# A change to a kernel

A Trainium2 kernel in raw Bass. Each change is traced through the code before it is run; then its result is given, and at the end why.

## The inputs

From the reference program:

~~~python
D_MODEL = 1024
BATCH = 1
SEQ = 512
DEPTH = 2
DEC_BATCH = 8
DEC_SEQ = 8
PAST_LEN = 4096
PAGE_SIZE = 128
D_PLE = 256
D_FF = 2816
D_HALF = D_MODEL // 2
H_A = 4
DK_A = D_HALF // H_A
DV_A = D_HALF // H_A
H_B = 4
DK_B = D_HALF // 2 // H_B
DV_B = D_HALF // H_B
GLA_RANK = 16
GLA_GATE_NORM = 16.0
H_C = 4
DK_C = D_MODEL // H_C
DV_C = 2 * D_MODEL // H_C
ROPE_THETA = 10000.0
CHUNK = 64
EPS = 1e-6
N_AB_LAYERS = (DEPTH + 1) // 2
N_RET_LAYERS = DEPTH // 2
AB_SIZES = (H_A * DK_A, H_A * DK_A, H_A * DV_A, H_A * DV_A,
            H_B * DK_B, H_B * DK_B, H_B * DV_B, GLA_RANK, H_B * DV_B)
RET_SIZES = (H_C * DK_C, H_C * DK_C, H_C * DV_C, H_C * DV_C)
kernel_name = "hgrn2_gla_retnet_macaron_step"
F32 = jnp.float32
_drawn_inputs = setup_inputs
def setup_inputs(seed: int = 0) -> dict:
    key = jax.random.key(seed)
    ks = iter(jax.random.split(key, 40))
    def nrm(shape, scale):
        return jax.random.normal(next(ks), shape, F32) * scale
    def gain(shape):
        return 1.0 + nrm(shape, 0.02)
    d_ab_in = sum(AB_SIZES)
    d_ret_in = sum(RET_SIZES)
    return {
        "x_prompt": nrm((BATCH, SEQ, D_MODEL), 1.0),
        "x_sample": nrm((DEC_BATCH, DEC_SEQ, D_MODEL), 1.0),
        "state_hgrn": nrm((N_AB_LAYERS, DEC_BATCH, H_A, DK_A, DV_A), 0.5),
        "state_gla": nrm((N_AB_LAYERS, DEC_BATCH, H_B, DK_B, DV_B), 0.5),
        "state_ret": nrm((N_RET_LAYERS, DEC_BATCH, H_C, DK_C, DV_C), 0.5),
        "p_prompt": nrm((DEPTH, BATCH, SEQ, D_PLE), 1.0),
        "p_sample": nrm((DEPTH, DEC_BATCH, DEC_SEQ, D_PLE), 1.0),
        "norm_ffn1": gain((DEPTH, D_MODEL)),
        "ffn1_w_in": nrm((DEPTH, D_MODEL, 2 * D_FF), D_MODEL ** -0.5),
        "ffn1_w_out": nrm((DEPTH, D_FF, D_MODEL), D_FF ** -0.5),
        "norm_mix": gain((DEPTH, D_MODEL)),
        "ab_w_in": nrm((N_AB_LAYERS, D_MODEL, d_ab_in), D_MODEL ** -0.5),
        "ab_w_gk2": nrm((N_AB_LAYERS, GLA_RANK, H_B * DK_B), GLA_RANK ** -0.5),
        "ab_b_gk": nrm((N_AB_LAYERS, H_B * DK_B), 0.1),
        "hgrn_lb_logits": nrm((N_AB_LAYERS + 1, H_A * DK_A), 0.5),
        "ab_gn_hgrn": gain((N_AB_LAYERS, DV_A)),
        "ab_gn_gla": gain((N_AB_LAYERS, DV_B)),
        "ab_w_out": nrm((N_AB_LAYERS, H_A * DV_A + H_B * DV_B, D_MODEL), D_MODEL ** -0.5),
        "ret_w_in": nrm((N_RET_LAYERS, D_MODEL, d_ret_in), D_MODEL ** -0.5),
        "ret_gn": gain((N_RET_LAYERS, DV_C)),
        "ret_w_out": nrm((N_RET_LAYERS, H_C * DV_C, D_MODEL), (H_C * DV_C) ** -0.5),
        "norm_ffn2": gain((DEPTH, D_MODEL)),
        "ffn2_w_in": nrm((DEPTH, D_MODEL, 2 * D_FF), D_MODEL ** -0.5),
        "ffn2_w_out": nrm((DEPTH, D_FF, D_MODEL), D_FF ** -0.5),
        "norm_ple": gain((DEPTH, D_MODEL)),
        "ple_w_gate": nrm((DEPTH, D_MODEL, D_MODEL), D_MODEL ** -0.5),
        "ple_w_proj": nrm((DEPTH, D_PLE, D_MODEL), D_PLE ** -0.5),
        "norm_final": gain((D_MODEL,)),
    }
def setup_inputs(seed=0):
    import zlib
    import numpy as np
    out = dict(_drawn_inputs(seed))
    spreads = {}
    factors = {'norm_ffn1': 3.616,
     'ab_gn_hgrn': 20.274,
     'ab_gn_gla': 20.114,
     'ret_gn': 61.032,
     'norm_ffn2': 5.853,
     'norm_ple': 64.0,
     'norm_final': 9.657}
    for name, (base, spread) in spreads.items():
        noise = np.random.default_rng([zlib.crc32(name.encode()), seed]).standard_normal(out[name].shape)
        drawn = base * np.exp(spread * noise) if base else spread * noise
        out[name] = __import__('jax').numpy.asarray(drawn.astype(out[name].dtype))
    for name, factor in factors.items():
        out[name] = (out[name] * factor).astype(out[name].dtype)
    return out
~~~

## The kernel

This version passes the check below. Parts that the changes do not touch are left out, as marked.

~~~python
import numpy as np
import concourse.bass as bass
import concourse.mybir as mybir
F32 = mybir.dt.float32
F32R = mybir.dt.float32r
I32 = mybir.dt.int32
ALU = mybir.AluOpType
ACT = mybir.ActivationFunctionType
P = 128
D = 1024
NB = D // P
TP, TS = 512, 64
T = TP + TS
TH = T // 2
NBAT, LS = 8, 8
DFF = 2816
# ... lines 17 to 22 stand in the diff
PAST = 4096
CT = TP + TS + TS + CH + 1 + 1
NORMS = ("norm_ffn1", "norm_mix", "norm_ffn2", "norm_ple")
N_FFN = sum(2 * j + NB for j in FF_PARTS)
N_HGRN, N_GLA, N_RET = 4, 6, 16
N_PIECES = 4 * N_FFN + H * N_HGRN + 1 + 2 * N_GLA + NB + H * N_RET + 2 * (NB + 2)
def early(eng, n):
    return n if isinstance(n, int) else eng.to_reg(n)
class Lin:
    def __init__(self, c, k=0, i=None, start=0):
        if i is None or isinstance(i, int):
            c, k = c + k * (i or 0), 0
        self.c, self.k, self.i, self.start = c, k, i, start
    def __add__(self, n):
        return Lin(self.c + n, self.k, self.i, self.start)
    def div(self, d):
        assert self.k % d == 0
        return Lin(self.c // d, self.k // d, self.i, self.start)
    def mod(self, d):
        assert self.k % d == 0
        return self.c % d
    def lowest(self):
        return self.c + self.k * self.start
    def value(self):
        return self.c if not self.k else self.i * self.k + self.c
FROM_ONE = ("taken0", "taken1", "o_done", "oss", "orms", "ot", "omixl", "kl", "turned_out", "gated", "silu",
            "hid_low", "rkv", "rmix", "rnew", "ratt", "rturned_out")
def count(name, n):
    n = n if isinstance(n, Lin) else Lin(n)
    assert n.lowest() >= 0 and (not n.k or n.lowest() > 0 or name in FROM_ONE), name
    return (n + 1 if name in FROM_ONE else n).value()
def two(ap):
    return ap.rearrange("p (a b) -> p a b", a=2)
def build(nc, d, out):
    at = [16512]
    def sb(name, cols, dt=F32, where=None):
        n = int(np.prod(cols)) * 4
        if where is None:
            where = at[0]
            at[0] = (where + n + 31) // 32 * 32
        return nc.alloc_sbuf_tensor_at(name, [P] + list(cols), dt, offset=where)
    x = sb("x", [NB, T])
    xh = sb("xh", [NB, T], F32R)
    xl = sb("xl", [NB, T], F32R)
    raw = sb("raw", [NRAW, D])
    wh = sb("wh", [2, D], F32R)
# ... lines 69 to 74 stand in the diff
    ident = sb("ident", [P])
    ones = sb("ones", [P])
    small = sb("small", [64])
    gnormA = small[:, 0:1]
# ... lines 79 to 82 left out
    batch_of = small[:, 16:24]
# ... lines 84 to 89 left out
    free = at[0]
# ... lines 91 to 94 left out
    at[0] = free
# ... lines 96 to 101 left out
    at[0] = free
# ... lines 103 to 119 left out
    S0 = sb("S0", [NBAT, P])
    Sn = sb("Sn", [NBAT, P])
    vm = sb("vm", [2, NBAT, P])
    masks = sb("masks", [NLEV, P], I32)
# ... lines 124 to 126 left out
    hout = [go[:, :], qz[:, :]]
    hsq = [sq[:, 1, :], kz[:, :]]
    gk2 = sq[0:16, 0, 0:2 * P]
    at[0] = free
# ... lines 131 to 137 stand in the diff
    rvt = sb("rvt", [CH + 1, 4 * P])
# ... lines 139 to 150 stand in the diff
    Ds = ctab[0:TS, TP:TP + TS]
    qdec = ctab[:, TP + TS:TP + 2 * TS]
# ... lines 153 to 158 stand in the diff
    ps = nc.alloc_psum_tensor("ps", [P, 8, 512], F32)
    sems = {}
    def S(name):
        if name not in sems:
            sems[name] = nc.alloc_semaphore(name)
        return sems[name]
# ... lines 165 to 205 left out
    def _(sp):
# ... lines 207 to 216 left out
        def piece(k, i):
            n = Lin(NRAW + k, NRAW, i)
            sp.wait_ge(S("lo_made"), count("lo_made", n + (1 - NRAW)))
            sp.dma_start(raw[:, k % NRAW, :], d["w"][n.value()]).then_inc(S(f"landed{k % NRAW}"), 16)
# ... lines 221 to 231 left out
    def _(pe):
# ... lines 233 to 275 left out
        def gated_group(ns, n, u, i, pair, previous_norm, following=True):
            G = lambda name, k: group_count(name, ns, i, pair, k)
            rows = [slice(0, P)] if ns == 1 else [slice(0, 64), slice(64, P)]
            def scores(lev):
# ... lines 280 to 301 left out
                for s in range(ns):
                    j = lev * ns + s
                    bank = 4 + j % 2
# ... lines 305 to 318 left out
            def free_turn():
                reached = early(pe, count("turned_out", G("turned_out", turn[0])))
# ... lines 321 to 355 left out
            def outputs(s):
                if s:
                    pe.wait_ge(S("orms"), count("orms", G("orms", s)))
                else:
                    pe.wait_ge(S("qu"), count("qu", G("qu", 8)))
                    pe.wait_ge(S("S0_in"), count("S0_in", G("S0_in", 16)))
                for c in range(CH):
                    t = slice(c * P, (c + 1) * P)
                    last = nc.tensor.matmul(ps[:, 4, t], lhsT=vt[:, s, c, :], rhs=att[:, s, t],
                                            start=True, stop=(c == 0))
                    if c:
                        last = nc.tensor.matmul(ps[:, 4, t], lhsT=St[rows[s], c - 1, :], rhs=qu[rows[s], 0, t],
                                                start=False, stop=True)
                last = nc.tensor.matmul(ps[:, 5, 0:TS], lhsT=vt[0:TS, s, CH, :], rhs=att[0:TS, s, TP:T],
                                        start=True, stop=True, skip_group_check=True)
                if s:
                    last.then_inc(S("own_tokens"), 1)
                    pe.wait_ge(S("own_tokens"), count("own_tokens", pair + 1))
                for b in range(NBAT):
                    t = slice(LS * b, LS * b + LS)
                    last = nc.tensor.matmul(ps[:, 5, t], lhsT=S0[rows[s], b, :],
                                            rhs=qu[rows[s], 0, TP + LS * b:TP + LS * b + LS],
                                            start=False, stop=True, skip_group_check=True)
                last.then_inc(S("o_done"), 1)
            v = lambda s, prompt: (lambda: turn_v(s, u + s, prompt))
            if ns == 1:
                between = {
# ... lines 383 to 389 left out
            else:
                between = {
# ... lines 392 to 423 left out
        def retention_head(n, u, i, before_last=False, last_head=False):
            R = lambda k, per: Lin(k, per, i)
            def turn_k(kk):
                pe.wait_ge(S("rturned_out"), count("rturned_out", R(kk, 6)))
# ... lines 428 to 432 left out
                nc.tensor.transpose(ps[0:TS, 6, 0:P], rk[:, kk, TP:T], ident[:, :]).then_inc(S("rturned"), 1)
            def turn_v(vb):
                pe.wait_ge(S(f"taken{(u + vb).mod(2)}"), count(f"taken{(u + vb).mod(2)}", (u + vb).div(2) + 1))
                pe.wait_ge(S("rturned_out"), count("rturned_out", R(2 + vb, 6)))
# ... lines 437 to 439 left out
            def scores(j):
                if j >= 2 and j < 4:
                    pe.wait_ge(S("ratt"), count("ratt", R(j - 1, 5)))
                if j == 4:
                    pe.wait_ge(S("rturned_out"), count("rturned_out", R(6, 6)))
                for kk in range(2):
                    if j < 4:
                        last = nc.tensor.matmul(ps[:, 4 + j % 2, 0:TP - P * j], lhsT=rk[:, kk, P * j:P * j + P],
                                                rhs=rq[:, kk, P * j:TP], start=(kk == 0), stop=(kk == 1))
                    else:
                        last = nc.tensor.matmul(ps[0:TS, 6, 0:TS], lhsT=rk[:, kk, TP:T], rhs=rq[:, kk, TP:T],
                                                start=(kk == 0), stop=(kk == 1))
                last.then_inc(S("rscores"), 1)
            def outputs(vb):
                if vb >= 2:
                    pe.wait_ge(S("ro_out"), count("ro_out", R(vb - 1, 5)))
                else:
                    pe.wait_ge(S("rturned_out"), count("rturned_out", R(3 + vb, 6)))
                    pe.wait_ge(S("ratt"), count("ratt", R(4, 5)))
                for j in range(CH):
                    last = nc.tensor.matmul(ps[:, 4 + vb % 2, P * j:TP], lhsT=rvt[:, j, vb * P:(vb + 1) * P],
                                            rhs=ratt[:, RAT[j]:RAT[j] + TP - P * j],
                                            start=(j == 0), stop=True, skip_group_check=True)
                last.then_inc(S("ro_done"), 1)
            def prompt_state(kk):
                pe.wait_ge(S("ro_out"), count("ro_out", R(3 + kk, 5)))
                for j in range(CH):
# ... lines 467 to 501 stand in the diff
                last.then_inc(S("rmean"), 1)
            def variance():
                pe.wait_ge(S("rcent"), count("rcent", R(4, 4)))
# ... lines 505 to 508 left out
                last.then_inc(S("rvar"), 1)
            between = {
                (0, 2): [lambda: turn_k(0)], (0, 3): [lambda: scores(0)], (1, 0): [lambda: turn_k(1)],
                (1, 1): [lambda: scores(1)], (1, 3): [lambda: turn_v(0)],
# ... lines 513 to 528 stand in the diff
                    for step in between.get((k, q), ()):
                        step()
                return run
# ... lines 532 to 538 stand in the diff
        def projection(n, u, ready=None, between={}):
            for m in range(NB):
                wait = lambda k: pe.wait_ge(S("rmixl"), count("rmixl", ready(k)))
# ... lines 542 to 549 stand in the diff
                    norm_sum(norm)
            unit(n, u, xin, NB, before=lambda k: pe.wait_ge(S("xl_made"), count("xl_made", NB * norm + k + 1)),
                 between=between)
        pe.wait_ge(S("ones"), count("ones", 1))
        for ph_ in phases:
            n, u, norm = Lin(ph_["n"]), Lin(ph_["u"]), ph_["norm"]
            if ph_["kind"] == "ffn":
# ... lines 557 to 560 left out
                for part, J in enumerate(FF_PARTS):
# ... lines 562 to 612 left out
    def _(act):
        def split(n, used):
            if n.c >= N_PIECES:
                return
            r = n.mod(NRAW)
            act.wait_ge(S(f"landed{r}"), count(f"landed{r}", Lin(16 * (n.c // NRAW + 1), 16 * n.k // NRAW, n.i)))
            act.wait_ge(S("unit"), count("unit", used))
            nc.scalar.activation(wh[:, n.mod(2), :], raw[:, r, :], ACT.Copy).then_inc(S("hi_made"), 1)
# ... lines 621 to 636 left out
        def gated_group(ns, n, u, i, pair, previous, following):
            G = lambda name, k: group_count(name, ns, i, pair, k)
            rounds = [0]
            def turn_out(dst, prompt):
                rounds[0] += 1
                act.wait_ge(S("turned"), count("turned", G("turned", rounds[0])))
                if prompt:
                    src = ps[:, 7, :].rearrange("p (c k) -> p c k", c=CH)
                    nc.scalar.activation(dst[:, 0:CH, :], src, ACT.Copy).then_inc(S("turned_out"), 1)
                else:
                    nc.scalar.activation(dst[0:TS, CH, :], ps[0:TS, 7, 0:P], ACT.Copy).then_inc(S("turned_out"), 1)
            def step(k):
                split(n + (k + 2), u + (k + 1))
# ... lines 650 to 729 left out
        def heads_high(ns, i, pair, s, heads=None):
            G = lambda name, k: group_count(name, ns, i, pair, k)
            for r in heads or range(ns):
# ... lines 733 to 735 left out
                nc.scalar.activation(dst, hout[r], ACT.Copy).then_inc(S("omixh"), 1)
        def retention_head(n, u, i, before_last=False, last_head=False):
            R = lambda k, per: Lin(k, per, i)
            o = 8 if last_head else 12
            def step(k):
                split(n + (k + 2), u + (k + 1 if k < o else o + 2 * (k - o + 1)))
            def turned_v(vb):
# ... lines 743 to 745 left out
                nc.scalar.activation(rvt[0:TS, CH, vb * P:(vb + 1) * P], ps[0:TS, 6, 0:P], ACT.Copy)\
                    .then_inc(S("rturned_out"), 1)
            def silu(gb):
                act.wait_ge(S(f"taken{(u + 4 + gb).mod(2)}"),
                            count(f"taken{(u + 4 + gb).mod(2)}", (u + 4 + gb).div(2) + 1))
                nc.scalar.activation(rg[:, gb, :], rv[:, gb % 2, :], ACT.Silu).then_inc(S("rgate"), 1)
            def output(vb):
                act.wait_ge(S("ro_done"), count("ro_done", R(vb + 1, 5)))
                nc.scalar.activation(ro[:, vb, 0:TP], ps[:, 4 + vb % 2, :], ACT.Copy).then_inc(S("ro_out"), 1)
            act.wait_ge(S("ctab_in"), count("ctab_in", R(16, 16)))
            for kk in range(2):
                if kk:
                    step(0)
                act.wait_ge(S("rturned"), count("rturned", R(1 + kk, 6)))
                for c in range(CH):
                    nc.scalar.activation(kd[:, c, kk * P:(kk + 1) * P], ps[:, 7, c * P:(c + 1) * P], ACT.Copy,
                                         scale=kdec[:, c:c + 1])
                nc.scalar.activation(kd[0:TS, CH, kk * P:(kk + 1) * P], ps[0:TS, 6, 0:P], ACT.Copy, scale=kdecs)\
                    .then_inc(S("rturned_out"), 1)
            step(1)
            turned_v(0)
# ... lines 767 to 775 stand in the diff
            output(3)
            step(5)
            silu(1)
            for kk in range(2):
                act.wait_ge(S("rstate"), count("rstate", R(kk + 1, 2)))
# ... lines 781 to 800 stand in the diff
            if last_head:
                step(10)
                step(11)
            for vb in range(4):
                act.wait_ge(S("rmix"), count("rmix", R(vb + 1, 4)))
                nc.scalar.activation(hid[0][:, vb, :], ro[:, vb, :], ACT.Copy).then_inc(S("rmixh"), 1)
            if not last_head:
                step(10)
                step(11)
                for k in range(12, 12 if before_last else 16):
                    step(k)
# ... lines 812 to 819 left out
        for ph_ in phases:
# ... lines 821 to 824 left out
            if ph_["kind"] == "ffn":
                j0 = ph_["j"]
                for part, J in enumerate(FF_PARTS):
                    with act.Fori(0, J // 2) as i:
                        for k in range(2):
# ... lines 830 to 833 left out
                            act.wait_ge(S("gated"), count("gated", j))
                            nc.scalar.activation(fs[:, k, :], fa[:, k, :], ACT.Silu).then_inc(S("silu"), 1)
                            act.wait_ge(S("gated"), count("gated", j + 1))
                            dst = hid[0][:, i * 2 + k, :]
                            nc.scalar.activation(dst, ff[:, k, :], ACT.Copy).then_inc(S("hid_high"), 1)
# ... lines 839 to 884 left out
            else:
                lay = ph_["layer"]
                act.wait_ge(S("praw_in"), count("praw_in", 16 * (lay + 1)))
                for k in range(2):
                    nc.scalar.activation(ph[:, k, :], praw[:, k, :], ACT.Copy).then_inc(S("p_high"), 1)
# ... lines 890 to 900 left out
    def _(dve):
        def split(n):
            if n.c >= N_PIECES:
                return
            dve.wait_ge(S("hi_made"), count("hi_made", n + 1))
            nc.vector.tensor_tensor(wl[:, n.mod(2), :], raw[:, n.mod(NRAW), :], wh[:, n.mod(2), :], ALU.subtract)\
                .then_inc(S("lo_made"), 1)
# ... lines 908 to 927 left out
        def gated_group(ns, n, u, i, pair, previous, following):
            G = lambda name, k: group_count(name, ns, i, pair, k)
            U = gU[:, :] if ns == 1 else decay[:, pair, :]
            def picked(lev):
                for s in range(ns):
                    j = lev * ns + s
                    reached = early(dve, count("scores", G("scores", j + 1)))
# ... lines 935 to 977 left out
            def gated(s):
                dve.wait_ge(S("sig"), count("sig", G("sig", 4 if ns == 1 else s + 1)))
                nc.vector.tensor_tensor(gate[:, s, :], gate[:, s, :], s1[:, :], ALU.mult).then_inc(S("gate"), 1)
# ... lines 981 to 1054 left out
            nc.vector.tensor_tensor(Sn[:, :, :], S0[:, :, :], Tb, ALU.mult).then_inc(S("s_new"), 1)
# ... lines 1056 to 1076 left out
        def keys_ready(i, ahead):
            h = i + ahead
            dve.wait_ge(S("sig"), count("sig", group_count("sig", 1, i, None, 4 * ahead + 2)))
            nc.vector.tensor_scalar(gU[:, :], s1[:, :], one_lb_at(h), lb_at(h), ALU.mult, ALU.add)
            nc.vector.tensor_scalar(gk[:, :], s2[:, :], one_lb_at(h), None, ALU.mult).then_inc(S("k_ready"), 1)
        def queries_ready(i, ahead):
            dve.wait_ge(S("sig"), count("sig", group_count("sig", 1, i, None, 4 * ahead + 3)))
            nc.vector.tensor_tensor(gq[:, :], gq[:, :], qz[:, :], ALU.mult).then_inc(S("q_ready"), 1)
# ... lines 1085 to 1091 left out
        def heads_output(ns, i, pair, s, heads=None):
            G = lambda name, k: group_count(name, ns, i, pair, k)
            for r in heads or range(ns):
                q = s - ns + 1 + r
                dve.wait_ge(S("orr"), count("orr", G("orr", 4 * (q + 1) // ns)))
                nc.vector.scalar_tensor_tensor(out=hout[r], in0=hout[r], scalar=gnormA if ns == 1 else gnormB,
                                               in1=hsq[r], op0=ALU.mult, op1=ALU.mult).then_inc(S("ot"), 1)
                dve.wait_ge(S("ot"), count("ot", G("ot", q + 1)))
                nc.vector.tensor_tensor(hout[r], hout[r], gate[:, r, :], ALU.mult).then_inc(S("omix"), 1)
# ... lines 1101 to 1104 left out
        def queries_keys(n, u, R, norm_steps=None):
            tail = norm_steps or [lambda: None] * 3
            def rotate(dst, second, first, k):
                dve.wait_ge(S(f"taken{(u + k).mod(2)}"), count(f"taken{(u + k).mod(2)}", (u + k).div(2) + 1))
                nc.vector.tensor_tensor(dst[:, 0, :], rz[:, 0, :], cosT[:, :], ALU.mult)
                nc.vector.tensor_tensor(rtd[:, :], rz[:, 1, :], sinT[:, :], ALU.mult).then_inc(S("rot_a"), 1)
# ... lines 1111 to 1127 left out
        def retention_head(n, u, i, before_last=False, last_head=False):
            R = lambda k, per: Lin(k, per, i)
            def picked(j):
                dve.wait_ge(S("rscores"), count("rscores", R(j + 1, 5)))
                if j == 0:
                    dve.wait_ge(S("ctab_in"), count("ctab_in", R(16, 16)))
                if j < 4:
                    nc.vector.tensor_tensor(ratt[:, RAT[j]:RAT[j] + TP - P * j], ps[:, 4 + j % 2, 0:TP - P * j],
# ... lines 1136 to 1148 stand in the diff
                    dve.wait_ge(S("rturned"), count("rturned", R(k + 1, 6)))
# ... lines 1150 to 1157 stand in the diff
                    dve.wait_ge(S("rgate"), count("rgate", R(gb - 1, 4)))
                else:
                    dve.wait_ge(S("rturned"), count("rturned", R(5 + gb, 6)))
                scaled(rv[:, gb % 2, :], u + (4 + gb))
                split(n + (6 + gb))
            def summed():
                dve.wait_ge(S("ro_out"), count("ro_out", R(5, 5)))
                nc.vector.tensor_tensor(rsum, ro[:, 0, :], ro[:, 1, :], ALU.add).then_inc(S("rsummed"), 1)
                for vb in (2, 3):
                    dve.wait_ge(S("rsummed"), count("rsummed", R(vb - 1, 3)))
                    nc.vector.tensor_tensor(rsum, rsum, ro[:, vb, :], ALU.add).then_inc(S("rsummed"), 1)
            def centred():
                dve.wait_ge(S("rmean"), count("rmean", R(1, 1)))
                for vb in range(4):
                    nc.vector.scalar_tensor_tensor(out=two(ro[:, vb, :]), in0=ps[:, 4:6, 0:TH], scalar=-1.0 / 512,
                                                   in1=two(ro[:, vb, :]), op0=ALU.mult, op1=ALU.add)\
                        .then_inc(S("rcent"), 1)
            def gated():
                dve.wait_ge(S("rgate"), count("rgate", R(4, 4)))
                for vb in range(4):
                    dve.wait_ge(S("rsq"), count("rsq", R(vb + 1, 4)))
                    nc.vector.scalar_tensor_tensor(out=ro[:, vb, :], in0=ro[:, vb, :], scalar=gnormR[:, vb:vb + 1],
                                                   in1=rg[:, vb, :], op0=ALU.mult, op1=ALU.mult)\
                        .then_inc(S("rnorm"), 1)
            def normed():
# ... lines 1183 to 1185 left out
                for vb in range(4):
                    dve.wait_ge(S("rnorm"), count("rnorm", R(vb + 1, 4)))
                    nc.vector.tensor_tensor(ro[:, vb, :], ro[:, vb, :], rr, ALU.mult).then_inc(S("rmix"), 1)
            if last_head:
                def projected(m):
# ... lines 1191 to 1211 stand in the diff
                if m % 2 == 1:
                    split(n + (14 + m // 2))
                add_to_x(m, u + (12 + m), 1.0)
        dve.wait_ge(S("small_in"), count("small_in", 32))
# ... lines 1216 to 1221 left out
        nc.vector.tensor_tensor(lbs, lbe[:, 0:4], lbe[:, 4:8], ALU.add).then_inc(S("lb"), 1)
# ... lines 1223 to 1225 left out
        nc.vector.tensor_tensor(lb, lbe[:, 0:4], lbs, ALU.mult).then_inc(S("lb"), 1)
        dve.wait_ge(S("lb"), count("lb", 4))
        nc.vector.tensor_scalar(one_lb, lb, -1.0, 1.0, ALU.mult, ALU.add).then_inc(S("lb"), 1)
# ... lines 1229 to 1231 left out
        for m in range(NB):
# ... lines 1233 to 1235 left out
            if m == 1:
                nc.vector.tensor_tensor(sqsum[:, :], sq[:, 0, :], sq[:, 1, :], ALU.add).then_inc(S("sqsum"), 1)
# ... lines 1238 to 1241 left out
        for ph_ in phases:
            n, u, norm = Lin(ph_["n"]), Lin(ph_["u"]), ph_["norm"]
            norm_inverse(norm)
            if ph_["kind"] == "ffn":
                j0 = ph_["j"]
                for part, J in enumerate(FF_PARTS):
                    with dve.Fori(0, J // 2) as i:
                        for k in range(2):
# ... lines 1250 to 1258 left out
                            nc.vector.tensor_tensor(ff[:, k, :], fs[:, k, :], fb[:, k, :], ALU.mult)\
                                .then_inc(S("gated"), 1)
# ... lines 1261 to 1269 left out
            elif ph_["kind"] == "ab":
# ... lines 1271 to 1274 left out
                nc.vector.tensor_tensor(two(lr[0:16, :]), ps[0:16, 2 * u.mod(2):2 * u.mod(2) + 2, 0:TH],
                                        two(rinv[0:16, :]), ALU.mult).then_inc(S(f"taken{u.mod(2)}"), 1)
# ... lines 1277 to 1279 left out
                for p in range(2):
                    nc.vector.tensor_scalar(two(gkz[p]), ps[:, 4 + 2 * p:6 + 2 * p, 0:TH], bgk[:, p:p + 1], None,
                                            ALU.add).then_inc(S("gkz_out"), 1)
# ... lines 1283 to 1350 left out
        for m in range(NB):
            dve.wait_ge(S("sq"), count("sq", NB * 8 + m + 1))
            nc.vector.scalar_tensor_tensor(out=x[:, m, :], in0=x[:, m, :], scalar=gains[:, 8, m:m + 1],
                                           in1=rinv[:, :], op0=ALU.mult, op1=ALU.mult).then_inc(S("y_ready"), 1)
    @block.gpsimd
    def _(pool):
        def norm_total(norm):
            for m in range(1, NB):
                pool.wait_ge(S("sq"), count("sq", NB * norm + m + 1))
                if m == 1:
                    if norm:
                        pool.wait_ge(S("norm_sum"), count("norm_sum", norm))
                    nc.gpsimd.tensor_tensor(sqsum[:, :], sq[:, 0, :], sq[:, 1, :], ALU.add).then_inc(S("sqsum"), 1)
# ... lines 1364 to 1367 left out
        def gated_group(ns, u, i, pair, previous):
            G = lambda name, k: group_count(name, ns, i, pair, k)
            U = gU[:, :] if ns == 1 else decay[:, pair, :]
            reached = early(pool, count("turned_out", G("turned_out", 0)))
            pool.wait_ge(S("ones"), 1)
            pool.wait_ge(S("turned_out"), reached)
# ... lines 1374 to 1378 left out
            reached = early(pool, count("kl", G("kl", 0)))
            pool.wait_ge(S("ones"), 1)
            pool.wait_ge(S("kl"), reached)
# ... lines 1382 to 1385 left out
            for lev in range(1, NLEV + 1):
# ... lines 1387 to 1389 left out
                if lev > 1:
                    if lev > 3:
                        pool.wait_ge(S("scores"), count("scores", G("scores", (lev - 1) * ns)))
                    elif lev == 2:
                        pool.wait_ge(S("turned_out"), count("turned_out", G("turned_out", 0)))
                    nc.gpsimd.tensor_tensor(kl[:, lev % 2, 0:R], gk[:, 0:R], gL[:, 0:R], ALU.mult).then_inc(S("kl"), 1)
# ... lines 1396 to 1412 left out
            pool.wait_ge(S("scores"), count("scores", G("scores", 7 * ns)))
            nc.gpsimd.tensor_tensor(kl[:, 0, :], gk[:, :], gL[:, :], ALU.mult).then_inc(S("kl"), 1)
            reached = early(pool, count("turned_out", G("turned_out", 2 * ns + 3)))
            pool.wait_ge(S("ones"), 1)
            pool.wait_ge(S("turned_out"), reached)
            dst = out["hgrn_p"][i] if ns == 1 else out["gla_p"][pair]
            pool.dma_start(dst, St[:, CH - 1, :]).then_inc(S("S_out"), 16)
            reached = early(pool, count("turned_out", G("turned_out", 2 * ns + 4)))
            pool.wait_ge(S("ones"), 1)
            pool.wait_ge(S("turned_out"), reached)
# ... lines 1423 to 1437 left out
        def rotate(u, R, dst, k, a, done):
            for c in (k - 1, k):
                pool.wait_ge(S(f"taken{(u + c).mod(2)}"), count(f"taken{(u + c).mod(2)}", (u + c).div(2) + 1))
            nc.gpsimd.tensor_tensor(dst[:, 1, :], rz[:, 1, :], cosT[:, :], ALU.mult)
            nc.gpsimd.tensor_tensor(rtp[:, :], rz[:, 0, :], sinT[:, :], ALU.mult).then_inc(S("rot_b"), 1)
            pool.wait_ge(S("rot_b"), count("rot_b", R(a, 2)))
            nc.gpsimd.tensor_tensor(dst[:, 1, :], dst[:, 1, :], rtp[:, :], ALU.add).then_inc(S(done), 1)
        def retention_head(u, i, before_last=False, last_head=False):
            R = lambda k, per: Lin(k, per, i)
# ... lines 1447 to 1483 stand in the diff
                if vb == 1:
                    nc.gpsimd.tensor_tensor(rsum, sq[:, 0, :], sq[:, 1, :], ALU.add).then_inc(S("rsqsum"), 1)
                else:
                    pool.wait_ge(S("rsqsum"), count("rsqsum", R(vb - 1, 3)))
                    nc.gpsimd.tensor_tensor(rsum, rsum, sq[:, vb % 2, :], ALU.add).then_inc(S("rsqsum"), 1)
            if not last_head:
                rotate(u + 8, lambda k, per: R(k + per, per), rq, 1, 1, "rot_q1")
# ... lines 1491 to 1494 left out
            if not last_head:
# ... lines 1496 to 1498 left out
        for ph_ in phases:
# ... lines 1500 to 1509 left out
            elif ph_["kind"] == "ab":
                pool.wait_ge(S("hid_low"), count("hid_low", ph_["j"]))
                pool.wait_ge(S("norm_sum"), count("norm_sum", norm + 1))
                pool.dma_start(masks[:, :, :], d["masks"]).then_inc(S("masks_in"), 16)
# ... lines 1514 to 1521 left out
                heads_low(2, None, 1, 1)
            elif ph_["kind"] == "ret":
                pool.wait_ge(S("hid_low"), count("hid_low", ph_["j"]))
# ... lines 1525 to 1531 stand in the diff
                rotate(u0, lambda k, per: Lin(k), rq, 1, 1, "rot_q1")
                rotate(u0, lambda k, per: Lin(k), rk, 3, 2, "rot_k1")
                with pool.Fori(0, H - 2) as i:
                    retention_head(Lin(ph_["u"] + 4, 12 + NB, i), i)
                retention_head(u0 + (4 + (H - 2) * (12 + NB)), H - 2, before_last=True)
                retention_head(u0 + (4 + (H - 1) * (12 + NB) - NB), H - 1, last_head=True)
                for b in range(4):
                    pool.wait_ge(S(f"rS0_in{b}"), count(f"rS0_in{b}", 16 * 2 * H))
                    pool.wait_ge(S(f"rS_out{b}"), count(f"rS_out{b}", 32 * H))
# ... lines 1541 to 1606 left out
def _constants():
    s, t = np.arange(P)[:, None], np.arange(P)[None, :]
    masks = np.zeros((P, NLEV, P), np.int32)
# ... lines 1610 to 1615 left out
    ang = (inv[:, None] * pos[None, :]).astype(np.float32).astype(np.float64)
    ctab = np.zeros((H, P, CT), np.float32)
    for h in range(H):
        lg = np.log1p(-np.exp2(-5.0 - h))
        r = np.arange(TP)[None, :] - np.arange(P)[:, None]
        ctab[h, :, 0:TP] = np.where(r >= 0, np.exp(lg * np.maximum(r, 0)) / 16, 0)
        s, t = np.arange(TS)[:, None], np.arange(TS)[None, :]
        ctab[h, 0:TS, TP:TP + TS] = np.where((s // LS == t // LS) & (t >= s), np.exp(lg * (t - s)) / 16, 0)
        ctab[h, :, TP + TS:TP + 2 * TS] = np.exp(lg * (np.arange(TS) % LS + 1))[None, :]
        o = TP + 2 * TS
        for c in range(CH):
# ... lines 1627 to 1633 stand in the diff
    from concourse.bass_utils import run_bass_kernel_spmd
    a = {k: np.asarray(v) for k, v in inputs.items()}
    gains = np.zeros((P, 9, NB), np.float32)
    for layer in range(2):
        for k, name in enumerate(NORMS):
            gains[:, 4 * layer + k] = _columns(a[name][layer])
    gains[:, 8] = _columns(a["norm_final"])
    small = np.zeros((P, 24), np.float32)
# ... lines 1642 to 1648 left out
    s_ret = a["state_ret"][0].transpose(1, 0, 2, 3).reshape(H * NBAT, 2, P, 4 * P).transpose(0, 2, 1, 3)
# ... lines 1650 to 1675 left out
~~~

## The check

Each version is built for the chip and then run in the instruction-level simulator with its race detector on. The run must end, and the outputs must be finite and agree with the reference within bounds. A version can fail by a data race, a semaphore race, a deadlock, NaN or inf, wrong values, a read of memory that it has not written, or a refusal by the build. The simulator fills memory that was never written with NaN and refuses most reads of bytes that still belong to an earlier tile.

## Change 1, to the kernel above

~~~diff
--- before.py
+++ after.py
@@ -17,6 +17,7 @@
 FF_PARTS = (8, 8, 6)
 H = 4
 CH = TP // P
+BATCHES = (0, 4, 1, 5, 2, 6, 3, 7)
 NRAW = 4
 NLEV = 7
 EPS = 1e-6
@@ -69,6 +70,7 @@
     wl = sb("wl", [2, D], F32R)
     rinv = sb("rinv", [T])
     rms = sb("rms", [T])
+    sq_at = at[0]
     sq = sb("sq", [2, T])
     sqsum = sb("sqsum", [T])
     gains = sb("gains", [9, NB])
@@ -131,7 +133,8 @@
     rz = sb("rz", [2, T])
     rtd = sb("rtd", [T])
     rtp = sb("rtp", [T])
-    kdm = sb("kdm", [NBAT, 2 * P], where=free)
+    so = sb("so", [2, 4 * P], where=free + 2 * T * 4)
+    kdm = sb("kdm", [4, 2 * P], where=sq_at)
     rq = sb("rq", [2, T])
     rk = sb("rk", [2, T])
     rv = sb("rv", [2, T])
@@ -139,12 +142,13 @@
     kd = sb("kd", [CH + 1, 2 * P])
     ratt = sb("ratt", [1280])
     ratts = sb("ratts", [TS])
-    qd = sb("qd", [2, TS])
+    qd = sb("qd", [2, TS + 32])
     rS0 = sb("rS0", [4, 2, 4 * P])
     rSt = sb("rSt", [2, 4 * P])
     ctab = sb("ctab", [CT])
     cosT = sb("cosT", [T])
     sinT = sb("sinT", [T])
+    sel = sb("sel", [2 * TS + 4])
     ro = sb("ro", [4, T], where=spare)
     rg = sb("rg", [4, T], where=spare + 8 * T * 4)
     Dm = ctab[:, 0:TP]
@@ -153,6 +157,8 @@
     kdec = ctab[:, TP + 2 * TS:TP + 2 * TS + CH]
     kdecs = ctab[0:TS, TP + 2 * TS + CH:TP + 2 * TS + CH + 1]
     gam = ctab[:, TP + 2 * TS + CH + 1:CT]
+    place = sel[:, 0:2 * TS].rearrange("p (r t) -> p r t", r=2)
+    row_of = sel[:, 2 * TS:2 * TS + 4]
     rr = rms[:, :]
     rsum = sqsum[:, :]
     RAT = [0, 512, 896, 1152]
@@ -467,35 +473,54 @@
                     last = nc.tensor.matmul(ps[:, 4 + kk, :], lhsT=kd[:, j, kk * P:(kk + 1) * P], rhs=rvt[:, j, :],
                                             start=(j == 0), stop=(j == CH - 1))
                 last.then_inc(S("rstate"), 1)
+            def old_states(r):
+                if r == 0:
+                    pe.wait_ge(S("qd"), count("qd", R(1, 1)))
+                    pe.wait_ge(S("qd_pad"), 1)
+                    pe.wait_ge(S("rturned_out"), count("rturned_out", R(6, 6)))
+                else:
+                    pe.wait_ge(S("rnew"), count("rnew", R(8, 16)))
+                for j in range(4):
+                    pe.wait_ge(S(f"rS0_in{j}"), count(f"rS0_in{j}", Lin(16 * (r + 1), 32, i)))
+                for kk in range(2):
+                    for j in range(4):
+                        b = BATCHES[4 * r + j]
+                        last = nc.tensor.matmul(ps[32 * j:32 * j + 32, 7, :], lhsT=qd[:, kk, LS * b:LS * b + 32],
+                                                rhs=rS0[:, j, kk, :], start=(kk == 0), stop=(kk == 1))
+                last.then_inc(S("rold"), 1)
             def own_tokens():
                 pe.wait_ge(S("ratt"), count("ratt", R(5, 5)))
+                pe.wait_ge(S("rnew"), count("rnew", R(8, 16)))
                 for vb in range(4):
                     nc.tensor.matmul(ps[:, 6, vb * TS:(vb + 1) * TS], lhsT=rvt[0:TS, CH, vb * P:(vb + 1) * P],
                                      rhs=ratts[0:TS, :], start=(vb == 0), stop=True, skip_group_check=True)
-                pe.wait_ge(S("kdm"), count("kdm", R(1, 1)))
-                pe.wait_ge(S("qd"), count("qd", R(1, 1)))
-            def sequence(b, kk):
-                if kk == 0:
-                    pe.wait_ge(S(f"rS0_in{b % 4}"), count(f"rS0_in{b % 4}", Lin(16 * (b // 4 + 1), 32, i)))
-                    for k in range(2):
-                        for vb in range(4):
-                            o = vb * TS + LS * b
-                            last = nc.tensor.matmul(ps[:, 6, o:o + LS], lhsT=rS0[:, b % 4, k, vb * P:(vb + 1) * P],
-                                                    rhs=qd[:, k, LS * b:LS * b + LS], start=False,
-                                                    stop=(k == 1), skip_group_check=True)
-                    if b == NBAT - 1:
-                        last.then_inc(S("ro_done"), 1)
-                j = 2 * b + kk
-                if j == 8:
-                    pe.wait_ge(S("rstate_out"), count("rstate_out", R(2, 2)))
-                elif j:
-                    pe.wait_ge(S("rnew"), count("rnew", R(j if j < 8 else j - 1, 16)))
-                bank = 5 if b >= 4 and kk == 0 else 7
-                nc.tensor.matmul(ps[:, bank, :], lhsT=kdm[0:TS, b, kk * P:(kk + 1) * P],
-                                 rhs=rvt[0:TS, CH, :], start=True, stop=True).then_inc(S("rkv"), 1)
+            def place_old(r):
+                pe.wait_ge(S("sel_in"), 16)
+                pe.wait_ge(S("rold_out"), count("rold_out", R(r + 1, 2)))
+                for vb in range(4):
+                    last = nc.tensor.matmul(ps[:, 6, vb * TS:(vb + 1) * TS], lhsT=so[:, r, vb * P:(vb + 1) * P],
+                                            rhs=place[:, r, :], start=False, stop=(r == 1), skip_group_check=True)
+                if r:
+                    last.then_inc(S("ro_done"), 1)
+            def new_states(q, kk):
+                j = 2 * q + kk
+                if j == 0:
+                    pe.wait_ge(S("kdm"), count("kdm", R(1, 1)))
+                    pe.wait_ge(S("ratt"), count("ratt", R(5, 5)))
+                    pe.wait_ge(S("rold_out"), count("rold_out", R(1, 2)))
+                elif j == 4:
+                    pe.wait_ge(S("ro_out"), count("ro_out", R(5, 5)))
+                    pe.wait_ge(S("rold_out"), count("rold_out", R(2, 2)))
+                else:
+                    pe.wait_ge(S("rnew"), count("rnew", R(2 * j, 16)))
+                for a in range(2):
+                    rows = slice(32 * a, 32 * a + 32)
+                    last = nc.tensor.matmul(ps[:, 6 + a, :], lhsT=kdm[rows, q, kk * P:(kk + 1) * P],
+                                            rhs=rvt[rows, CH, :], start=True, stop=True)
+                last.then_inc(S("rkv"), 1)
             def mean():
                 pe.wait_ge(S("rsummed"), count("rsummed", R(3, 3)))
-                pe.wait_ge(S("rnew"), count("rnew", R(16, 16)))
+                pe.wait_ge(S("rstate_out"), count("rstate_out", R(2, 2)))
                 for a in range(2):
                     last = nc.tensor.matmul(ps[:, 4 + a, 0:TH], lhsT=ones[:, :], rhs=sqsum[:, a * TH:(a + 1) * TH],
                                             start=True, stop=True)
@@ -513,16 +538,14 @@
                 (2, 0): [lambda: scores(2)], (2, 2): [lambda: turn_v(1)],
                 (3, 0): [lambda: scores(3)], (3, 2): [lambda: turn_v(2)],
                 (4, 0): [lambda: outputs(0)], (4, 1): [lambda: turn_v(3)], (4, 2): [lambda: outputs(1)],
-                (4, 3): [lambda: scores(4)],
-                (5, 0): [own_tokens, lambda: sequence(0, 0)], (5, 1): [lambda: sequence(0, 1), lambda: outputs(2)],
-                (5, 2): [lambda: sequence(1, 0)], (5, 3): [lambda: sequence(1, 1), lambda: outputs(3)],
-                (6, 0): [lambda: sequence(2, 0), lambda: prompt_state(0)], (6, 1): [lambda: sequence(2, 1)],
-                (6, 2): [lambda: sequence(3, 0), lambda: prompt_state(1)], (6, 3): [lambda: sequence(3, 1)],
-                (7, 0): [lambda: sequence(4, 0), lambda: sequence(4, 1)],
-                (7, 1): [lambda: sequence(5, 0), lambda: sequence(5, 1)],
-                (7, 2): [lambda: sequence(6, 0), lambda: sequence(6, 1)],
-                (7, 3): [lambda: sequence(7, 0), lambda: sequence(7, 1)],
-                (9, 0): [mean], (10, 0): [variance],
+                (4, 3): [lambda: scores(4), lambda: old_states(0)],
+                (5, 0): [lambda: new_states(0, 0)], (5, 1): [lambda: outputs(2), lambda: new_states(0, 1)],
+                (5, 2): [lambda: new_states(1, 0)], (5, 3): [lambda: outputs(3), lambda: new_states(1, 1)],
+                (6, 0): [lambda: prompt_state(0)], (6, 2): [lambda: prompt_state(1)],
+                (7, 2): [lambda: old_states(1)], (7, 3): [own_tokens, lambda: place_old(0)],
+                (8, 0): [lambda: place_old(1)], (8, 1): [lambda: new_states(2, 0)],
+                (8, 2): [lambda: new_states(2, 1)], (8, 3): [lambda: new_states(3, 0)],
+                (9, 0): [lambda: new_states(3, 1), mean], (10, 1): [variance],
             }
             def put_in(k):
                 def run(q):
@@ -532,7 +555,9 @@
             for k in range(8 if last_head else 12):
                 unit(n + k, u + k, xin, NB, between=put_in(k))
             if last_head:
-                projection(n + 8, u + 8, between={0: mean, 3: variance})
+                projection(n + 8, u + 8, between={
+                    0: [lambda: place_old(1), lambda: new_states(2, 0)], 1: [lambda: new_states(2, 1), mean],
+                    2: [lambda: new_states(3, 0)], 3: [lambda: new_states(3, 1)], 4: [variance]})
                 projection(n + 12, u + (8 + NB), ready=lambda k: Lin(4 * (H - 1) + k + 1))
             elif not before_last:
                 projection(n + 12, u + 12, ready=lambda k: R(k + 1, 4))
@@ -542,8 +567,8 @@
                 if m == 0 and ready is None:
                     pe.wait_ge(S("rmixl"), count("rmixl", 4 * (H - 1)))
                 unit(n + m // 2, u + m, hin, 4, w0=4 * (m % 2), before=wait if m == 0 and ready else None)
-                if m in between:
-                    between[m]()
+                for step in between.get(m, ()):
+                    step()
         def first_unit(norm, n, u, quarter=2):
             def between(q):
                 if q == quarter:
@@ -767,9 +792,13 @@
             for k in range(2, 4):
                 turned_v(k - 1)
                 step(k)
+            def old_out(r):
+                act.wait_ge(S("rold"), count("rold", R(r + 1, 2)))
+                nc.scalar.activation(so[:, r, :], ps[:, 7, :], ACT.Copy).then_inc(S("rold_out"), 1)
             output(0)
             turned_v(3)
             output(1)
+            old_out(0)
             step(4)
             silu(0)
             output(2)
@@ -781,20 +810,18 @@
                 nc.scalar.activation(rSt[:, kk, :], ps[:, 4 + kk, :], ACT.Copy).then_inc(S("rstate_out"), 1)
             step(6)
             silu(2)
+            old_out(1)
             step(7)
             silu(3)
             act.wait_ge(S("ro_done"), count("ro_done", R(5, 5)))
             nc.scalar.activation(ro[:, :, TP:T], ps[:, 6, 0:4 * TS].rearrange("p (v t) -> p v t", v=4), ACT.Copy)\
                 .then_inc(S("ro_out"), 1)
-            if not last_head:
-                step(8)
+            step(8)
             for vb in range(4):
                 act.wait_ge(S("rcent"), count("rcent", R(vb + 1, 4)))
                 if vb >= 2:
                     act.wait_ge(S("rsqsum"), count("rsqsum", R(vb - 1, 3)))
                 nc.scalar.activation(sq[:, vb % 2, :], ro[:, vb, :], ACT.Square).then_inc(S("rsq"), 1)
-            if last_head:
-                step(8)
             step(9)
             act.wait_ge(S("rvar"), count("rvar", R(1, 1)))
             nc.scalar.activation(two(rr), ps[:, 4:6, 0:TH], ACT.Sqrt, bias=eps, scale=1.0 / 512).then_inc(S("rrms"), 1)
@@ -1136,13 +1163,12 @@
                                             Dm[:, 0:TP - P * j], ALU.mult).then_inc(S("ratt"), 1)
                 else:
                     nc.vector.tensor_tensor(ratts[0:TS, :], ps[0:TS, 6, 0:TS], Ds, ALU.mult).then_inc(S("ratt"), 1)
-            def sequence(b):
-                for kk in range(2):
-                    bank = 5 if b >= 4 and kk == 0 else 7
-                    dve.wait_ge(S("rkv"), count("rkv", R(2 * b + kk + 1, 16)))
-                    nc.vector.scalar_tensor_tensor(out=rS0[:, b % 4, kk, :], in0=rS0[:, b % 4, kk, :], scalar=gam,
-                                                   in1=ps[:, bank, :], op0=ALU.mult, op1=ALU.add)\
-                        .then_inc(S("rnew"), 1)
+            def new_states(q, kk):
+                dve.wait_ge(S("rkv"), count("rkv", R(2 * q + kk + 1, 8)))
+                for a in range(2):
+                    st = rS0[:, (2 * q + a) % 4, kk, :]
+                    nc.vector.scalar_tensor_tensor(out=st, in0=st, scalar=gam, in1=ps[:, 6 + a, :],
+                                                   op0=ALU.mult, op1=ALU.add).then_inc(S("rnew"), 1)
             for k in range(4):
                 picked(k)
                 if k >= 2:
@@ -1150,8 +1176,8 @@
                 scaled(rv[:, k % 2, :], u + k)
                 split(n + (k + 2))
             for gb in range(4):
-                for b in ((), (0, 1), (2, 3), (4, 5, 6, 7))[gb]:
-                    sequence(b)
+                for q, kk in ((), ((0, 0), (0, 1), (1, 0)), ((1, 1),), ())[gb]:
+                    new_states(q, kk)
                 if gb == 0:
                     picked(4)
                 if gb >= 2:
@@ -1191,21 +1217,27 @@
                     add_to_x(m, u + (8 + m), 1.0)
                 summed()
                 projected(0)
+                new_states(2, 0)
+                projected(1)
+                split(n + 10)
+                new_states(2, 1)
                 centred()
-                projected(1)
+                projected(2)
+                new_states(3, 0)
                 gated()
-                split(n + 10)
-                projected(2)
                 projected(3)
                 split(n + 11)
+                new_states(3, 1)
+                projected(4)
                 normed()
-                for m in range(4, NB):
+                for m in range(5, NB):
                     projected(m)
                     if m % 2 == 1:
                         split(n + (10 + m // 2))
                 return
             queries_keys(n + 8, u + 8, lambda k, per: R(k + per, per),
-                         [summed, lambda: (centred(), gated()), normed])
+                         [lambda: (summed(), new_states(2, 0), new_states(2, 1)),
+                          lambda: (new_states(3, 0), new_states(3, 1), centred(), gated()), normed])
             if before_last:
                 return
             for m in range(NB):
@@ -1447,37 +1479,42 @@
             pool.wait_ge(S("ctab_in"), count("ctab_in", R(16, 16)))
             pool.wait_ge(S("rot_q0"), count("rot_q0", R(1, 1)))
             pool.wait_ge(S("rot_q1"), count("rot_q1", R(1, 1)))
-            nc.gpsimd.tensor_tensor(qd[:, :, :], rq[:, :, TP:T], qdec.unsqueeze(1).broadcast_to([P, 2, TS]), ALU.mult)\
+            nc.gpsimd.tensor_tensor(qd[:, :, 0:TS], rq[:, :, TP:T], qdec.unsqueeze(1).broadcast_to([P, 2, TS]), ALU.mult)\
                 .then_inc(S("qd"), 1)
             pool.wait_ge(S("rturned_out"), count("rturned_out", R(2, 6)))
             pool.wait_ge(S("rot_k0"), count("rot_k0", R(1, 1)))
             pool.wait_ge(S("rot_k1"), count("rot_k1", R(1, 1)))
-            nc.gpsimd.tensor_tensor(kdm[0:TS, :, :], kd[0:TS, CH, :].unsqueeze(1).broadcast_to([TS, NBAT, 2 * P]),
-                                    batch_of[0:TS, :].unsqueeze(2).broadcast_to([TS, NBAT, 2 * P]), ALU.mult)\
+            pool.wait_ge(S("sel_in"), 16)
+            nc.gpsimd.tensor_tensor(kdm[0:TS, :, :], kd[0:TS, CH, :].unsqueeze(1).broadcast_to([TS, 4, 2 * P]),
+                                    row_of[0:TS, :].unsqueeze(2).broadcast_to([TS, 4, 2 * P]), ALU.mult)\
                 .then_inc(S("kdm"), 1)
             def reload(b):
                 reached = early(pool, count(f"rS_out{b % 4}", Lin(16 * (b // 4 + 1), 32, i)))
                 pool.wait_ge(S("ones"), 1)
                 pool.wait_ge(S(f"rS_out{b % 4}"), reached)
-                pool.dma_start(rS0[:, b % 4, :, :], d["s_ret"][(Lin(b + 4, NBAT, i)).value()])\
+                ahead = Lin(BATCHES[(b + 4) % NBAT] + (b + 4) // NBAT * NBAT, NBAT, i)
+                pool.dma_start(rS0[:, b % 4, :, :], d["s_ret"][ahead.value()])\
                     .then_inc(S(f"rS0_in{b % 4}"), 16)
             def store_prompt():
                 reached = early(pool, count("rstate_out", R(2, 2)))
                 pool.wait_ge(S("ones"), 1)
                 pool.wait_ge(S("rstate_out"), reached)
                 pool.dma_start(out["ret_p"][i], rSt[:, :, :]).then_inc(S("rSt_stored"), 16)
-            for b in range(NBAT):
-                reached = early(pool, count("rnew", R(2 * b + 2, 16)))
+            for q in range(4):
+                reached = early(pool, count("rnew", R(4 * q + 4, 16)))
                 pool.wait_ge(S("ones"), 1)
                 pool.wait_ge(S("rnew"), reached)
-                pool.dma_start(out["ret_s"][Lin(b, NBAT, i).value()], rS0[:, b % 4, :, :])\
-                    .then_inc(S(f"rS_out{b % 4}"), 16)
-                if b and (b <= 4 or not last_head):
-                    reload(b - 1)
-                if b == 3:
+                for b in (2 * q, 2 * q + 1):
+                    pool.dma_start(out["ret_s"][Lin(BATCHES[b], NBAT, i).value()], rS0[:, b % 4, :, :])\
+                        .then_inc(S(f"rS_out{b % 4}"), 16)
+                if q == 1:
                     store_prompt()
+                if q and (q <= 2 or not last_head):
+                    reload(2 * q - 2)
+                    reload(2 * q - 1)
             if not last_head:
                 load_tables(i + 1)
+                reload(NBAT - 2)
                 reload(NBAT - 1)
             for vb in range(1, 4):
                 pool.wait_ge(S("rsq"), count("rsq", R(vb + 1, 4)))
@@ -1525,7 +1562,9 @@
                 pool.dma_start(cosT[:, :], d["cosT"]).then_inc(S("rope_in"), 16)
                 pool.dma_start(sinT[:, :], d["sinT"]).then_inc(S("rope_in"), 16)
                 for b in range(4):
-                    pool.dma_start(rS0[:, b, :, :], d["s_ret"][b]).then_inc(S(f"rS0_in{b}"), 16)
+                    pool.dma_start(rS0[:, b, :, :], d["s_ret"][BATCHES[b]]).then_inc(S(f"rS0_in{b}"), 16)
+                pool.dma_start(sel[:, :], d["sel"]).then_inc(S("sel_in"), 16)
+                nc.gpsimd.memset(qd[:, :, TS:TS + 32], 0.0).then_inc(S("qd_pad"), 1)
                 pool.wait_ge(S("rope_in"), count("rope_in", 32))
                 load_tables(0)
                 u0 = Lin(ph_["u"])
@@ -1627,7 +1666,12 @@
             ctab[h, :, o + c] = np.exp(lg * (TP - 1 - (c * P + np.arange(P)))) / 16
         ctab[h, 0:TS, o + CH] = np.exp(lg * (LS - 1 - np.arange(TS) % LS)) / 16
         ctab[h, :, o + CH + 1] = np.exp(lg * LS)
-    return {"masks": masks, "cosT": np.cos(ang).astype(np.float32), "sinT": np.sin(ang).astype(np.float32),
+    sel = np.zeros((P, 2 * TS + 4), np.float32)
+    for j, b in enumerate(BATCHES):
+        for t in range(LS):
+            sel[32 * (j % 4) + t, j // 4 * TS + LS * b + t] = 1
+    sel[0:TS, 2 * TS:] = np.arange(TS)[:, None] % 32 // LS == np.arange(4)[None, :]
+    return {"masks": masks, "sel": sel, "cosT": np.cos(ang).astype(np.float32), "sinT": np.sin(ang).astype(np.float32),
             "ctab": ctab, "ident": np.eye(P, dtype=np.float32)}
 def kernel(**inputs):
     from concourse import bacc
~~~

### Trace

1. The hunks in order.
   - Constants: `BATCHES` is added, a batch order that pairs b with b+4.
   - Buffers: `sq_at` marks `sq`; `so` lies at `free + 2*T*4`; `kdm` shrinks to [4,256] and moves onto `sq`; `qd` gains 32 columns; `sel` is new.
   - PE: `sequence` is replaced by `old_states` (bank 7, `rold`), `place_old` (bank 6, `ro_done`) and `new_states` (banks 6 and 7, `rkv`). `mean` now waits for `rstate_out`. The schedule tables and `projection`'s `between` are rewritten.
   - ACT: `old_out` (`so`, `rold_out`) is added, and `step(8)` goes before the squares in every head.
   - DVE: `new_states` gives two `rnew` increments per `rkv`, and the order in both tails changes.
   - Pool: `qd` and its pad, `kdm`, the stores, the reloads, the first loads and the `sel` load change.
   - Host: `sel` is built.

2. `so`: does it overlap something live? `rz` takes 2*T*4 = 4608 bytes at `free`, so `so` (4096 bytes) covers `rtd` and part of `rtp` (2304 bytes each).
   - ACT writes `so` after `rold`. PE sends that after waiting for `qd`, and Pool forms `qd` after `rot_q0` and `rot_q1`. The `rturned_out` wait covers the transposes of k.
   - The next rotation needs unit u+8 and later. `place_old(1)` sits inside that unit, at (8,0), and the Trainium skill's TensorE page says matmuls complete in program order. This overlap closes.

3. `qd` and `sel`: who writes them first? Columns 0 to 63 come from the Pool multiply and 64 to 95 from the memset. For b=7 the slice `LS * b:LS * b + 32` is 56:88, inside 96. PE waits for both `qd` and `qd_pad`. `sel` is loaded by DMA, and both its users wait for `sel_in` at 16. The four 32-column outputs write all 128 partitions of bank 7, so `so` holds no unwritten row when `place_old` reads K=128. The declaration of `d["sel"]` is among lines left out.

4. Banks 6 and 7, first half of a head. `new_states(0, 0)` waits for `ratt` 5 (bank 6 was read by `picked(4)`) and `rold_out` 1 (bank 7 was read by ACT). j=1, 2, 3 wait for `rnew` 2, 4, 6, which cover both banks of the preceding pair. `own_tokens` and `old_states(1)` wait for `rnew` 8. j=4 waits for `ro_out` 5 and `rold_out` 2. Each handover of these banks has a wait.

5. Count of `rnew`. Eight `new_states` per head give 16 increments, agreeing with `R(..., 16)`. `rkv` falls to 8 per head, which matches `R(2 * q + kk + 1, 8)`. `rnew` and `rkv` add one base increment through `FROM_ONE`; the numbers below leave it off.

6. Reloads of `rS0`: does each slot's second load come before `old_states(1)` needs it? PE's lines are `for j in range(4): pe.wait_ge(S(f"rS0_in{j}"), count(f"rS0_in{j}", Lin(16 * (r + 1), 32, i)))`. In head i=0, r=0 needs 16 on each semaphore, met by the four first loads. r=1 needs 32 on all four.
   - Pool q=0: waits for `rnew` 4, stores order positions 0 and 1, and reloads nothing (`if q and ...`).
   - Pool q=1: waits for `rnew` 8, stores 2 and 3, runs `store_prompt`, then `reload(0)` and `reload(1)`. `rS0_in0` and `rS0_in1` reach 32.
   - Pool q=2: first `reached = early(pool, count("rnew", R(4 * q + 4, 16)))`, which is 12, and `pool.wait_ge(S("rnew"), reached)`. Only past that wait do `reload(2)` and `reload(3)` follow, the calls that would bring `rS0_in2` and `rS0_in3` to 32.

7. Can `rnew` reach 12 without those two reloads? Increments 9 to 12 come from DVE's `new_states(2, 0)` and `new_states(2, 1)`, which wait for `rkv` 5 and 6. PE sends those from its own calls at (8,1) and (8,2). PE's list puts `(7, 2): [lambda: old_states(1)]` earlier, and PE stops there waiting for `rS0_in2` at 32 while it holds 16. So PE waits for Pool's reload, Pool waits for DVE's `rnew` 12, DVE waits for PE's `rkv`, and PE is still at (7,2).

8. Is there another source of `rS0_in2`? The printed increments are the first loads in the `ret` branch (16 each) and `reload`. `reload(NBAT - 2)` serves the next head and stands after the whole q loop, past the same wait. The wait at `store_prompt` is not part of the cycle: `rstate_out` 2 comes from `prompt_state(1)` at (6,2), ahead of (7,2). Nothing breaks the cycle, and it holds from head 0, whatever the timing.

9. `kdm` on `sq`, last head. `kdm` q=3 is floats 768 to 1023, inside `sq[:, 1, :]` (576 to 1151). The table for `projection` puts `mean` at m=1 but `new_states(3, 0)` and `new_states(3, 1)` at m=2 and m=3.
   - ACT's square of vb=1 waits only for `rcent` 2, which DVE's `centred()` gives before its `new_states(3, 0)`.
   - No printed wait keeps that write behind PE's reads of `kdm`. This is a real unordered overlap, but it belongs to the fourth head.
   - In the other heads `new_states(3, 1)` precedes `mean` on PE, so the squares come after.

10. `kdm` written in the next head: Pool itself read the earlier squares after `rsq` 4, so its later write follows ACT's writes. That overlap is ordered.

11. Weighing. The cycle of steps 6 to 8 is certain on every schedule and is met in the first retention head. The `sq`/`kdm` overlap lies three heads later and would not be reached. The forecast is that the run stops with PE at `rS0_in2`, Pool at `rnew` and DVE at `rkv`.

Verdict before the run: it deadlocks (chance of passing: 3 in 100).

### Result

The version deadlocked.

~~~text
DeadlockException: Deadlock detected!
simulate(): machine quiescent with 7 timeline(s) still parked — deadlock:
  Core 0: DVE waits for PE, PE waits for PL, PL waits for DVE.
  The program has branches, so an instruction said to be still to come may never run.
  Core 0: DVE is stuck at I-19101 (TensorTensor, kernel.py:940): unit (Sem136) is 268 and must be >= 269. PE I-9269 (Matmult, kernel.py:264) adds 1 on each pass of its loop, and PE is stuck in that loop at I-9786; 111 more instructions would add to it.
  Core 0: PE is stuck at I-9786 (EventSemaphore, just before kernel.py:488): rS0_in2 (Sem163) is 16 and must be >= 32. PL I-20861 (DMACopy, kernel.py:1496) would add 16, but comes 4 instructions after I-20851, where PL is stuck; 4 more instructions would add to it.
  Core 0: PL is stuck at I-20851 (DMACopy, kernel.py:1508): rnew (Sem114) is 9 and must be >= 13. DVE I-19054 (TensorScalarPtr, kernel.py:1170) adds 1 on each pass of its loop, and DVE is stuck in that loop at I-19101; 47 more instructions would add to it.
  Core 0: SP is stuck at I-21313 (FusedRegOps, just before kernel.py:226): lo_made (Sem131) is 264 and must be >= 265. DVE I-18989 (TensorTensor, kernel.py:933) adds 1 on each pass of its loop, and DVE is stuck in that loop at I-19101; 87 more instructions would add to it.
  Core 0: ACT is stuck at I-16195 (Activation, kernel.py:797): rold (Sem165) is 1 and must be >= 2. PE I-9581 (Matmult, kernel.py:488) adds 1 on each pass of its loop, and PE is stuck in that loop at I-9786; 5 more instructions would add to it.
~~~

## Trying a fix

Steps 6 to 8 found this: PE waits at rS0_in2 16 of 32, PL at rnew 9 of 13 (base included), DVE for PE. `reload(2)` and `reload(3)` must precede Pool's q=2 wait. Step 9's `kdm` overlap needs an ACT wait in the last head too.

~~~diff
--- before.py
+++ after.py
@@ -820,4 +820,6 @@
             for vb in range(4):
                 act.wait_ge(S("rcent"), count("rcent", R(vb + 1, 4)))
+                if last_head and vb == 1:
+                    act.wait_ge(S("rkv"), count("rkv", R(8, 8)))
                 if vb >= 2:
                     act.wait_ge(S("rsqsum"), count("rsqsum", R(vb - 1, 3)))
@@ -1510,7 +1512,10 @@
                 if q == 1:
                     store_prompt()
-                if q and (q <= 2 or not last_head):
-                    reload(2 * q - 2)
-                    reload(2 * q - 1)
+                if q == 1:
+                    for b in range(4):
+                        reload(b)
+                if q == 3 and not last_head:
+                    reload(4)
+                    reload(5)
             if not last_head:
                 load_tables(i + 1)
~~~

After `rnew` 8 all four slots are stored and reloaded, so `old_states(1)` gets its 32s; the loads per slot still total 2*H. In the last head `rkv` 8 needs only `rnew` 14, which DVE gives before `gated()`, so the new wait should close no cycle. The main risk is the left-out order inside `queries_keys`: PE now waits for `rnew` within units 8 and 9, and a tail step placed too late would block it. Chance of passing: 71 in 100.

The patched version deadlocked.

~~~text
DeadlockException: Deadlock detected!
simulate(): machine quiescent with 22 timeline(s) still parked — deadlock:
  core 0 I-11775: parked on DeviceAcquire { device: Engine { engine: PE, component: WAIT_STAGE }, role: OTHER, parts: DeviceParts { mask: 65535, mode: 0 } }
  core 0 I-11775: parked on SemWait { wait: SyncWait { sync_type: semaphore, id: 175, ant_name: Some("rsqsum"), wait_mode: sem_ge_imm, wait_value: Some(12), wait_reg: None }, receive_overhead_ns: 29 }
  core 0 I-11776: parked on DeviceAcquire { device: Engine { engine: PE, component: WAIT_STAGE }, role: OTHER, parts: DeviceParts { mask: 65535, mode: 0 } }
  core 0 I-11778: parked on DeviceAcquire { device: Engine { engine: PE, component: WAIT_STAGE }, role: OTHER, parts: DeviceParts { mask: 65535, mode: 0 } }
[cut]
~~~

### A second try, on top of the first

The first fault is gone: the head-0 cycle no longer shows. The cut message now parks PE on `rsqsum` 12, which is `R(3, 3)` with i=3, so the last head; this is another fault that the first hid. Pool's `rsqsum` adds stand after its q loop, where q=3 waits for `rnew` 16. In that head DVE runs `gated()` before `new_states(3, 1)`, which gives 15 and 16. `gated()` needs `rsq` 3; ACT's square of vb=2 needs `rsqsum` 1 from Pool. DVE waits for ACT, ACT for Pool, Pool for DVE; PE, likely in `variance`, waits behind them. The change set this off by putting `new_states(3, 1)` after `gated()`. A repair can give `rnew` 16 before DVE waits for the squares, as the other heads' tail already does; the two calls are therefore put in that order.

~~~diff
--- before.py
+++ after.py
@@ -1227,8 +1227,8 @@
                 projected(2)
                 new_states(3, 0)
+                new_states(3, 1)
                 gated()
                 projected(3)
                 split(n + 11)
-                new_states(3, 1)
                 projected(4)
                 normed()
~~~

PE's unit m=3 needs only `projected(1)` and pieces already split, and its `new_states(3, 1)` needs `rnew` 14, so `rkv` 8 comes without `gated()`. DVE then gives `rnew` 16, Pool leaves its loop and the squares run. The counts are unchanged. What remains is a race that the two deadlocks hid, most likely over a left-out user of `sq` or the banks, or wrong values. Chance of passing: 80 in 100.

The patched version passed the check.

The run confirms that the three edits together end both deadlocks and pass; it was not run on a chip. It tested no hunk alone, so the added `rkv` 8 wait rests on the printed order. The patch cures the faults. It gives up, in the last head, an overlap of the square of vb=1 with `new_states(3, 0)` and `new_states(3, 1)`; moving `mean` behind both was another place, but only with DVE's `centred()` moved behind its `new_states(3, 0)`: `centred()` waits for `rmean`, and PE's `new_states(3, 1)` waits for `rnew` 14. The cut message of the first try shows PE's waits alone; the cycle of DVE, ACT and Pool is read from the printed code, and the passing run agrees with it. That `rsqsum` is waited for in `variance` is a guess at left-out lines.

## Why change 1 failed

The code decides the first case: a wait whose missing increment lies behind that wait's own consequences. Before the change, `sequence(b, 0)` waited for one slot only, `rS0_in{b % 4}`, and Pool's `reload(b - 1)` needed no result of a batch that was still waiting for that load. A chip would hang too; the Trainium skill's page on debugging hangs names unsatisfiable semaphore waits as a cause.

The second case has the same rule, through a queue's program order: an engine must not wait for another engine's later work before it gives what that engine needs to get there. Before the change DVE gave all 16 `rnew` in its `gb` loop, ahead of `summed()`, so Pool's last wait never depended on `gated()`.

The trace in hindsight. Steps 6 to 8 decided it, and their `rS0_in2` (16 of 32) and `rnew` (8 of 12, printed as 9 of 13) agree with the message.

Steps 7 and 11 are false on one point: "DVE waits for PE's rkv" and "DVE at `rkv`". DVE was parked earlier, on `unit` at 268 against 269; the edge from DVE to PE, and so the cycle, is unchanged.

Step 9's `sq`/`kdm` overlap in the last head was not reached in the failing version. It follows from the printed order: `mean` precedes `new_states(3, 0)`, and the moved `step(8)` waits only for `landed` and for units up to m=1. The patched version orders it by ACT's wait for `rkv` 8. No step found the last head's second cycle, over `gated()`, `rsqsum` and `rnew` 16.

To carry over. When a wait is widened from one slot's reload to all slots of a round, check that every reload of that round is issued before the loading engine's next wait on results which that round itself produces. When work is moved later in one engine's order, check each wait that it now stands behind against the engines that need its increments.
